# Attention scores kept negated, so that one minimum reduction gives the softmax shift, with the vector engine's per-slot work reordered

A Trainium2 kernel in raw Bass, reviewed for correctness before it was run.

## The reference

~~~python
import math
import jax, jax.numpy as jnp
from jax import lax
import numpy as np
D_MODEL = 1024
BATCH = 1
SEQ = 1024
DEPTH = 2
DEC_BATCH = 1
DEC_SEQ = 64
PAST_LEN = 256
CHUNK = 64
Q_BLOCK = 128
N_EVEN = (DEPTH + 1) // 2
N_ODD = DEPTH // 2
HEAD_DIM = 64
H_A = 4
DK_A = HEAD_DIM
DV_A = 2 * HEAD_DIM
H_B = 8
DK_B = HEAD_DIM
H_C = D_MODEL // HEAD_DIM
C_PAST_CHUNKS = 8
C_BAND_PAST = C_PAST_CHUNKS * CHUNK
REL_CLIP = 256
D_FF = 4 * D_MODEL
NORM_EPS = 1e-6
A_QK = H_A * 2 * DK_A
A_V = H_A * DV_A
B_QK = H_B * DK_B
D_IN_EVEN = 2 * A_QK + A_V + 3 * B_QK + H_B
D_MIX = A_V + B_QK
NEG_INF = -1e30
kernel_name = 'hybrid_streaming_encoder_step'
def rmsnorm(x, g):
    xf = x.astype(jnp.float32)
    y = xf * lax.rsqrt(jnp.mean(xf * xf, axis=-1, keepdims=True) + NORM_EPS)
    return (y * g.astype(jnp.float32)).astype(x.dtype)
def alibi_slopes():
    return 2.0 ** (-8.0 * jnp.arange(1, H_A + 1, dtype=jnp.float32) / H_A)
def diff_attention(q, k, v, q_pos, k_pos, lam):
    s = jnp.einsum('bqhmd,bkhmd->bmhqk', q, k).astype(jnp.float32) * (DK_A ** -0.5)
    dist = jnp.abs(q_pos[:, None] - k_pos[None, :]).astype(jnp.float32)
    bias = -alibi_slopes()[:, None, None] * dist
    visible = (k_pos[None, :] // CHUNK) <= (q_pos[:, None] // CHUNK)
    p = jax.nn.softmax(jnp.where(visible, s + bias, NEG_INF), axis=-1)
    w = p[:, 0] - lam * p[:, 1]
    return jnp.einsum('bhqk,bkhd->bqhd', w.astype(v.dtype), v)
def forgetting_attention(q, k, v, cum_q, cum_k, q_pos, k_pos):
    s = jnp.einsum('bqhd,bkhd->bhqk', q, k).astype(jnp.float32) * (DK_B ** -0.5)
    decay = jnp.swapaxes(cum_q, 1, 2)[..., :, None] - jnp.swapaxes(cum_k, 1, 2)[..., None, :]
    visible = k_pos[None, :] <= q_pos[:, None]
    p = jax.nn.softmax(jnp.where(visible, s + decay, NEG_INF), axis=-1)
    return jnp.einsum('bhqk,bkhd->bqhd', p.astype(v.dtype), v)
def chunk_band_attention(q, k, v, q_pos, k_pos, table):
    s = jnp.einsum('bqhd,bkhd->bhqk', q, k).astype(jnp.float32) * (HEAD_DIM ** -0.5)
    rel = jnp.clip(q_pos[:, None] - k_pos[None, :], -REL_CLIP, REL_CLIP) + REL_CLIP
    bias = table.astype(jnp.float32)[:, rel]
    qc = q_pos[:, None] // CHUNK
    kc = k_pos[None, :] // CHUNK
    visible = (k_pos[None, :] >= 0) & (kc <= qc) & (kc >= qc - C_PAST_CHUNKS)
    p = jax.nn.softmax(jnp.where(visible, s + bias, NEG_INF), axis=-1)
    return jnp.einsum('bhqk,bkhd->bqhd', p.astype(v.dtype), v)
def diff_lambda(lq1, lk1, lq2, lk2, lam_init):
    f = jnp.float32
    return (jnp.exp(jnp.sum(lq1.astype(f) * lk1.astype(f)))
            - jnp.exp(jnp.sum(lq2.astype(f) * lk2.astype(f))) + lam_init)
def even_project(h, w_in, b_f):
    B, T, _ = h.shape
    z = h @ w_in
    cuts = np.cumsum([A_QK, A_QK, A_V, B_QK, B_QK, B_QK]).tolist()
    qa, ka, va, qb, kb, vb, fz = jnp.split(z, cuts, axis=-1)
    qa = qa.reshape(B, T, H_A, 2, DK_A)
    ka = ka.reshape(B, T, H_A, 2 * DK_A)
    va = va.reshape(B, T, H_A, DV_A)
    qb = qb.reshape(B, T, H_B, DK_B)
    kb = kb.reshape(B, T, H_B, DK_B)
    vb = vb.reshape(B, T, H_B, DK_B)
    logf = jax.nn.log_sigmoid(fz.astype(jnp.float32) + b_f.astype(jnp.float32))
    return qa, ka, va, qb, kb, vb, logf
def even_merge(oa, ob, subln_g, lam_init, w_out):
    B, T = oa.shape[:2]
    oa = rmsnorm(oa, subln_g) * (1.0 - lam_init)
    o = jnp.concatenate([oa.reshape(B, T, A_V), ob.reshape(B, T, B_QK)], axis=-1)
    return o @ w_out
def even_mixer_prompt(h, w_in, b_f, lam, subln_g, lam_init, w_out):
    B, T, _ = h.shape
    qa, ka, va, qb, kb, vb, logf = even_project(h, w_in, b_f)
    cum = jnp.cumsum(logf, axis=1)
    pos = jnp.arange(T, dtype=jnp.int32)
    ka5 = ka.reshape(B, T, H_A, 2, DK_A)
    def block(i):
        start = i * Q_BLOCK
        q_pos = start + jnp.arange(Q_BLOCK, dtype=jnp.int32)
        oa = diff_attention(lax.dynamic_slice_in_dim(qa, start, Q_BLOCK, axis=1), ka5, va, q_pos, pos, lam)
        ob = forgetting_attention(lax.dynamic_slice_in_dim(qb, start, Q_BLOCK, axis=1), kb, vb,
                                  lax.dynamic_slice_in_dim(cum, start, Q_BLOCK, axis=1), cum, q_pos, pos)
        return oa, ob
    oa, ob = lax.map(block, jnp.arange(T // Q_BLOCK, dtype=jnp.int32))
    oa = jnp.moveaxis(oa, 0, 1).reshape(B, T, H_A, DV_A)
    ob = jnp.moveaxis(ob, 0, 1).reshape(B, T, H_B, DK_B)
    return even_merge(oa, ob, subln_g, lam_init, w_out), (ka, va, kb, vb, logf)
def even_mixer_sample(h, c_ka, c_va, c_kb, c_vb, c_logf, w_in, b_f, lam, subln_g, lam_init, w_out):
    B, T, _ = h.shape
    P = c_ka.shape[1]
    qa, ka, va, qb, kb, vb, logf = even_project(h, w_in, b_f)
    ka_all = jnp.concatenate([c_ka, ka], axis=1).reshape(B, P + T, H_A, 2, DK_A)
    va_all = jnp.concatenate([c_va, va], axis=1)
    kb_all = jnp.concatenate([c_kb, kb], axis=1)
    vb_all = jnp.concatenate([c_vb, vb], axis=1)
    cum = jnp.cumsum(jnp.concatenate([c_logf.astype(jnp.float32), logf], axis=1), axis=1)
    q_pos = P + jnp.arange(T, dtype=jnp.int32)
    k_pos = jnp.arange(P + T, dtype=jnp.int32)
    oa = diff_attention(qa, ka_all, va_all, q_pos, k_pos, lam)
    ob = forgetting_attention(qb, kb_all, vb_all, cum[:, P:], cum, q_pos, k_pos)
    return even_merge(oa, ob, subln_g, lam_init, w_out), (ka, va, kb, vb, logf)
def odd_project(h, w_in):
    B, T, _ = h.shape
    q, k, v = jnp.split(h @ w_in, 3, axis=-1)
    return (q.reshape(B, T, H_C, HEAD_DIM), k.reshape(B, T, H_C, HEAD_DIM), v.reshape(B, T, H_C, HEAD_DIM))
def odd_mixer_prompt(h, w_in, table, w_out):
    B, T, _ = h.shape
    q, k, v = odd_project(h, w_in)
    pad = ((0, 0), (C_BAND_PAST, 0), (0, 0), (0, 0))
    kp = jnp.pad(k, pad)
    vp = jnp.pad(v, pad)
    band = C_BAND_PAST + CHUNK
    def chunk_fn(c):
        start = c * CHUNK
        q_pos = start + jnp.arange(CHUNK, dtype=jnp.int32)
        k_pos = start - C_BAND_PAST + jnp.arange(band, dtype=jnp.int32)
        return chunk_band_attention(lax.dynamic_slice_in_dim(q, start, CHUNK, axis=1),
                                    lax.dynamic_slice_in_dim(kp, start, band, axis=1),
                                    lax.dynamic_slice_in_dim(vp, start, band, axis=1),
                                    q_pos, k_pos, table)
    o = lax.map(chunk_fn, jnp.arange(T // CHUNK, dtype=jnp.int32))
    o = jnp.moveaxis(o, 0, 1).reshape(B, T, D_MODEL)
    W = min(C_BAND_PAST, T)
    return o @ w_out, (k[:, T - W:], v[:, T - W:])
def odd_mixer_sample(h, c_k, c_v, past_len, w_in, table, w_out):
    B, T, _ = h.shape
    W = c_k.shape[1]
    q, k, v = odd_project(h, w_in)
    k_all = jnp.concatenate([c_k, k], axis=1)
    v_all = jnp.concatenate([c_v, v], axis=1)
    q_pos = past_len + jnp.arange(T, dtype=jnp.int32)
    k_pos = past_len - W + jnp.arange(W + T, dtype=jnp.int32)
    o = chunk_band_attention(q, k_all, v_all, q_pos, k_pos, table).reshape(B, T, D_MODEL)
    return o @ w_out, (k_all[:, T:], v_all[:, T:])
def squared_relu_mlp(h, w_up, w_down):
    u = jax.nn.relu(h @ w_up)
    return (u * u) @ w_down
def setup_inputs(seed: int = 0) -> dict:
    key = jax.random.key(seed)
    ks = jax.random.split(key, 32)
    def nrm(k, shape, scale=1.0):
        return scale * jax.random.normal(k, shape, jnp.float32)
    w_c = min(C_BAND_PAST, PAST_LEN)
    return {
        'x_prompt': nrm(ks[0], (BATCH, SEQ, D_MODEL)),
        'x_sample': nrm(ks[1], (DEC_BATCH, DEC_SEQ, D_MODEL)),
        'cache_a_k': nrm(ks[2], (N_EVEN, DEC_BATCH, PAST_LEN, H_A, 2 * DK_A)),
        'cache_a_v': nrm(ks[3], (N_EVEN, DEC_BATCH, PAST_LEN, H_A, DV_A)),
        'cache_b_k': nrm(ks[4], (N_EVEN, DEC_BATCH, PAST_LEN, H_B, DK_B)),
        'cache_b_v': nrm(ks[5], (N_EVEN, DEC_BATCH, PAST_LEN, H_B, DK_B)),
        'cache_b_logf': jax.nn.log_sigmoid(2.0 + nrm(ks[6], (N_EVEN, DEC_BATCH, PAST_LEN, H_B), 0.5)),
        'cache_c_k': nrm(ks[7], (N_ODD, DEC_BATCH, w_c, H_C, HEAD_DIM)),
        'cache_c_v': nrm(ks[8], (N_ODD, DEC_BATCH, w_c, H_C, HEAD_DIM)),
        'w_in_even': nrm(ks[9], (N_EVEN, D_MODEL, D_IN_EVEN), D_MODEL ** -0.5),
        'b_forget': 2.0 + nrm(ks[10], (N_EVEN, H_B), 0.1),
        'lam_q1': nrm(ks[11], (N_EVEN, DK_A), 0.1),
        'lam_k1': nrm(ks[12], (N_EVEN, DK_A), 0.1),
        'lam_q2': nrm(ks[13], (N_EVEN, DK_A), 0.1),
        'lam_k2': nrm(ks[14], (N_EVEN, DK_A), 0.1),
        'subln_g': 1.0 + nrm(ks[15], (N_EVEN, DV_A), 0.05),
        'w_out_even': nrm(ks[16], (N_EVEN, D_MIX, D_MODEL), D_MIX ** -0.5),
        'w_in_odd': nrm(ks[17], (N_ODD, D_MODEL, 3 * D_MODEL), D_MODEL ** -0.5),
        'rel_bias': nrm(ks[18], (N_ODD, H_C, 2 * REL_CLIP + 1), 0.5),
        'w_out_odd': nrm(ks[19], (N_ODD, D_MODEL, D_MODEL), D_MODEL ** -0.5),
        'g_pre_mix': 1.0 + nrm(ks[20], (DEPTH, D_MODEL), 0.05),
        'g_post_mix': 1.0 + nrm(ks[21], (DEPTH, D_MODEL), 0.05),
        'g_pre_ffn': 1.0 + nrm(ks[22], (DEPTH, D_MODEL), 0.05),
        'g_post_ffn': 1.0 + nrm(ks[23], (DEPTH, D_MODEL), 0.05),
        'w_ffn_up': nrm(ks[24], (DEPTH, D_MODEL, D_FF), D_MODEL ** -0.5),
        'w_ffn_down': nrm(ks[25], (DEPTH, D_FF, D_MODEL), D_FF ** -0.5),
    }
def reference(x_prompt, x_sample, cache_a_k, cache_a_v, cache_b_k, cache_b_v, cache_b_logf,
              cache_c_k, cache_c_v, w_in_even, b_forget, lam_q1, lam_k1, lam_q2, lam_k2,
              subln_g, w_out_even, w_in_odd, rel_bias, w_out_odd, g_pre_mix, g_post_mix,
              g_pre_ffn, g_post_ffn, w_ffn_up, w_ffn_down):
    past_len = cache_b_logf.shape[2]
    xp, xs = x_prompt, x_sample
    even_p, even_s, odd_p, odd_s = [], [], [], []
    for l in range(DEPTH):
        hp = rmsnorm(xp, g_pre_mix[l])
        hs = rmsnorm(xs, g_pre_mix[l])
        if l % 2 == 0:
            e = l // 2
            lam_init = 0.8 - 0.6 * math.exp(-0.3 * l)
            lam = diff_lambda(lam_q1[e], lam_k1[e], lam_q2[e], lam_k2[e], lam_init)
            mp, rp = even_mixer_prompt(hp, w_in_even[e], b_forget[e], lam, subln_g[e], lam_init, w_out_even[e])
            ms, rs = even_mixer_sample(hs, cache_a_k[e], cache_a_v[e], cache_b_k[e], cache_b_v[e], cache_b_logf[e],
                                       w_in_even[e], b_forget[e], lam, subln_g[e], lam_init, w_out_even[e])
            even_p.append(rp)
            even_s.append(rs)
        else:
            o = l // 2
            mp, rp = odd_mixer_prompt(hp, w_in_odd[o], rel_bias[o], w_out_odd[o])
            ms, rs = odd_mixer_sample(hs, cache_c_k[o], cache_c_v[o], past_len, w_in_odd[o], rel_bias[o], w_out_odd[o])
            odd_p.append(rp)
            odd_s.append(rs)
        xp = xp + rmsnorm(mp, g_post_mix[l])
        xs = xs + rmsnorm(ms, g_post_mix[l])
        xp = xp + rmsnorm(squared_relu_mlp(rmsnorm(xp, g_pre_ffn[l]), w_ffn_up[l], w_ffn_down[l]), g_post_ffn[l])
        xs = xs + rmsnorm(squared_relu_mlp(rmsnorm(xs, g_pre_ffn[l]), w_ffn_up[l], w_ffn_down[l]), g_post_ffn[l])
    new_pa_k = jnp.stack([r[0] for r in even_p])
    new_pa_v = jnp.stack([r[1] for r in even_p])
    new_pb_k = jnp.stack([r[2] for r in even_p])
    new_pb_v = jnp.stack([r[3] for r in even_p])
    new_pb_logf = jnp.stack([r[4] for r in even_p])
    new_pc_k = jnp.stack([r[0] for r in odd_p])
    new_pc_v = jnp.stack([r[1] for r in odd_p])
    new_sa_k = jnp.stack([r[0] for r in even_s])
    new_sa_v = jnp.stack([r[1] for r in even_s])
    new_sb_k = jnp.stack([r[2] for r in even_s])
    new_sb_v = jnp.stack([r[3] for r in even_s])
    new_sb_logf = jnp.stack([r[4] for r in even_s])
    new_sc_k = jnp.stack([r[0] for r in odd_s])
    new_sc_v = jnp.stack([r[1] for r in odd_s])
    return (xp, xs, new_pa_k, new_pa_v, new_pb_k, new_pb_v, new_pb_logf, new_pc_k, new_pc_v,
            new_sa_k, new_sa_v, new_sb_k, new_sb_v, new_sb_logf, new_sc_k, new_sc_v)
_drawn_inputs = setup_inputs
def setup_inputs(seed=0):
    import zlib
    import numpy as np
    out = dict(_drawn_inputs(seed))
    spreads = {}
    factors = {}
    for name, (base, spread) in spreads.items():
        noise = np.random.default_rng([zlib.crc32(name.encode()), seed]).standard_normal(out[name].shape)
        drawn = base * np.exp(spread * noise) if base else spread * noise
        out[name] = __import__('jax').numpy.asarray(drawn.astype(out[name].dtype))
    for name, factor in factors.items():
        out[name] = (out[name] * factor).astype(out[name].dtype)
    return out
~~~

## The kernel before

This version passed the check below.

Parts that the change does not touch are left out, as marked.

~~~python
import concourse.bass as bass
from concourse import mybir
from contextlib import ExitStack, contextmanager
P = 128
D_MODEL, D_FF = 1024, 4096
KT_D = D_MODEL // P
N_PROMPT, N_SAMPLE, N_CACHE = 1024, 64, 256
TOK = N_PROMPT + N_SAMPLE
CHUNKS = [(0, 384), (384, 384), (768, 320)]
GROUPS = 8
FF_GROUPS = 8
KCOLS = N_PROMPT + N_CACHE + N_SAMPLE
QCOLS = TOK + 64
C_BAND = 640
SAMPLE = 8
SLOTS = [[7], [6], [5], [4], [3, 2], [1, SAMPLE], [0]]
SLOTS_LAST = [[2], [1], [0], [5], [4], [3], [7], [6], [SAMPLE]]
SLOT_END = {"A": [28, 56, 82, 106, 132, 156, 174, 194, 216],
            "B": [28, 56, 82, 106, 132, 156, 174, 194, 216],
            "C": [26, 50, 72, 94, 122, 150, 170, 192, 216],
            "last": [0, 14, 30, 46, 63, 85, 107, 129, 150, 171, 192]}
VALUES_AT = 4
PRODUCTS = {k: [(t, m) for t in range(9) for m in range(3 * KT_D)] for k in "ABC"}
# ... lines 24 to 31 left out
NEG = -1e30
EPS = 1e-6
LAM_INIT = 0.2
N_MM = 3 * KT_D
# ... lines 36 to 48 left out
class Section:
    def __init__(self, kind, layer, reps, per, units=0, att="", g0=0, proj=False, f=0, last=False, nxt=0):
        self.kind, self.layer, self.reps, self.per = kind, layer, reps, per
        self.units = units
# ... lines 53 to 57 left out
    def until(self, s):
        return sum(len(slot) for slot in self.slots[:max(s, 0)])
    def blocks(self, s):
        return range(self.until(s), self.until(s + 1)) if 0 <= s < len(self.slots) else ()
    def spot(self, k):
# ... lines 63 to 66 left out
    def end(self, name):
        return self.base.get(name, 0) + self.per.get(name, 0) * self.reps
    def pick(self, i, first, per):
        return first if self.reps == 1 else i * per + first
STAGE = [0, 1, 2, 0]
def stage_loads(units):
    return {f"ld{s}": 16 * sum(STAGE[u] == s for u in units) for s in range(3)}
def add(*counts):
    out = {}
    for c in counts:
        for name, v in c.items():
            out[name] = out.get(name, 0) + v
    return out
FROM_ONE = ("S", "ttr", "T", "tA", "tD", "pv", "oe", "oa", "ot", "ost")
def make_sections():
    out = []
    triple, quad = stage_loads(range(3)), stage_loads(range(4))
    def attention(layer, kind, g0, reps, proj):
        per = dict(qkhi=2, qklo=2, S=18, ttr=18, nm=18, ex=18, ri=9, T=10, tA=10, pv=9, oe=9,
                   bias=16 if kind == "A" else 32, vc=16, kst=16, vst=16, evD=9 * proj)
        if kind == "A":
            per.update(tD=1, cs=9, comb=9, ms=9, rs=9, on2=9, ot=9, oa=9)
        else:
            per.update(tD=10, sc=18)
        if kind == "C":
            per.update(cm=1)
        if proj:
            per = add(per, dict(D=9, whi=3, wlo=3, kc=16, ost=16), triple)
        else:
            per = add(per, dict(D=8, evA=8, whi=9, wlo=9, os0=16, os1=16, os2=16, os3=16, ohi=21, olo=21, o7h=3, o7l=3),
                      stage_loads([3]), quad, quad)
# ... lines 98 to 124 left out
SECTIONS, TOTALS, UNITS = make_sections()
def section(kind, layer, last=False):
    return next(s for s in SECTIONS if s.kind == kind and s.layer == layer and (not last or s.last))
NORMS = {0: dict(pre=("pre_mix", 0)), 1: dict(post=("post_mix", 0), pre=("pre_ffn", 0)),
         2: dict(post=("post_ffn", 0), pre=("pre_mix", 1)), 3: dict(post=("post_mix", 1), pre=("pre_ffn", 1)),
         4: dict(post=("post_ffn", 1))}
JOBS = [(n, c, part) for n in range(5)
        for c, part in (((0, "post"), (0, "pre"), (1, "post"), (2, "post"), (1, "pre"), (2, "pre")) if n % 2 else
                        ((0, "post"), (1, "post"), (0, "pre"), (2, "post"), (1, "pre"), (2, "pre"))) if part in NORMS[n]]
GAINS = [(which, layer) for which in ("pre_mix", "post_mix", "pre_ffn", "post_ffn") for layer in (0, 1)]
def nth_of(n, c, part):
    return [j for j in JOBS if j[2] == part].index((n, c, part))
AFTER_OUT = {
# ... lines 138 to 144 left out
AFTER_FF = {
# ... lines 146 to 152 left out
AT_END = {
# ... lines 154 to 158 left out
LAST_TICK = 13
# ... lines 160 to 163 left out
SQUARES = {1: 2 * KT_D, 2: 3 * KT_D, 3: 2 * KT_D, 4: 3 * KT_D}
# ... lines 165 to 170 left out
NORM_ON = 9
NORM_ON_FF = 5
OUT_TICK = 11
def build_program(nc, x_in, w_in, gains_in, subg_in, bf_in, lam_in, kcache, vcache, logf_cache, alibi, rel_bias,
                  ident_in, below_in, above_in, y_out, k_out, v_out, logf_out, vband_out):
    f32, f32r, bf16 = mybir.dt.float32, mybir.dt.float32r, mybir.dt.bfloat16
    ALU, ACT, AX = mybir.AluOpType, mybir.ActivationFunctionType, mybir.AxisListType
    ctx = ExitStack()
    with ctx:
        spot = [-(-nc.sbuf_base // 32) * 32]
        def place(name, offset, shape, dt=f32, size=4):
# ... lines 182 to 184 left out
            return nc.alloc_sbuf_tensor_at(name, shape, dt, offset=offset), offset + -(-size // 32) * 32
        def own(name, shape, dt=f32, size=4):
            t, spot[0] = place(name, spot[0], shape, dt, size)
            return t
        XH, XL = own("XH", [P, 8 * TOK], f32r), own("XL", [P, 8 * TOK], f32r)
        WH = [own(f"WH{s}", [P, 8 * P], f32r) for s in range(4)]
        WL = [own(f"WL{s}", [P, 8 * P], f32r) for s in range(4)]
        WS = [own(f"WS{s}", [P, 8 * P]) for s in range(3)]
        ident, ones = own("ident", [P, P]), own("ones", [P, P])
        below, above = own("below", [P, 192], bf16, 2), own("above", [P, 192], bf16, 2)
        G = own("G", [P, 8 * KT_D])
        subg, bF, nlam = own("subg", [P, 1]), own("bF", [8, 1]), own("nlam", [P, 1])
        RB = own("RB", [P, TOK])
        halfpow = own("halfpow", [P, 3])
        factors = own("factors", [P, 6])
        ST, RS = factors[:, 0:3], factors[:, 3:6]
        M, NM, L, RI = (own(n, [P, 8]) for n in ("M", "NM", "L", "RI"))
        stats = own("stats", [P, 14])
        CS, MS, RSO = (stats[:, 4 * n:4 * n + 4] for n in range(3))
        hold = stats[:, 12:13]
        r, xb = spot[0], 8 * TOK * 4
        XRES, _ = place("XRES", r, [P, 8 * TOK])
        U, _ = place("U", r, [P, 8 * TOK], f32r)
        ACC, z = place("ACC", r + xb, [P, 8 * TOK])
        QT, z1 = place("QT", z, [P, TOK])
        KT, z1 = place("KT", z1, [P, KCOLS])
        VT, z1 = place("VT", z1, [P, TOK])
        TU, z2 = place("TU", z, [P, 2, 384])
        TS, _ = place("TS", z2, [P, 2, 384])
        SQ, z1 = place("SQ", z1, [P, 2, 384])
        OC0, _ = place("OC0", z, [P, KT_D * CHUNKS[0][1]])
        PSO = RB
# ... lines 217 to 230 left out
        ZF, _ = place("ZF", f0, [8, KCOLS])
        FA, _ = place("FA", f0 + KCOLS * 4, [8, KCOLS])
# ... lines 233 to 238 left out
        NC, _ = place("NC", f0 - KCOLS * 4, [8, KCOLS])
        RB0, _ = place("RB0", z + (TOK + KCOLS + 384) * 4, [16, 513])
        RB1, _ = place("RB1", z + (2 * TOK + KCOLS) * 4, [16, 768])
        x_scr = [nc.dram_tensor(f"x_scr{n}", (P, 8 * TOK), f32).ap() for n in range(3)]
        o_scr = nc.dram_tensor("o_scr", (GROUPS, P, TOK), f32).ap()
        nc_scr = nc.dram_tensor("nc_scr", (8, KCOLS), f32).ap()
        rel_t = nc.dram_tensor("rel_scr", (16, 768), f32)
        toep_scr = nc.dram_tensor("toep_scr", (16, P, C_BAND), f32).ap()
        ps = ctx.enter_context(nc.psum_tensor("ps", [P, 8, 512], f32))
        def semaphore(name):
            return ctx.enter_context(nc.semaphore("s_" + name))
        names = ("D evA evD "
                 "ld0 ld1 ld2 whi wlo "
                 "qkhi qklo kc vc kst vst bias cm "
                 "S ttr nm ex ri sc cs comb "
                 "T tA tD pv oe "
                 "ms rs on2 ot oa "
                 "ost os0 os1 os2 os3 ohi olo o7h o7l "
                 "uhi um uu").split()
        sem = {n: semaphore(n) for n in names}
        sem.update({n: semaphore(n) for n in (
            "x0h xi0 xi1 xi2 evG zz sq0 red xl0 xl1 xl2 xst0 xst1 xst2 "
            "sqo sum sqx tr ps sta st pw dg rb rbc gn ym ya yst xs xu hh hl").split()})
        sem.update({n: semaphore(n) for n in "gain const pad ones fz fabs fexp flog fl flogf fscan fst fnc lamdot lamexp lam rbias rel rels toep vb".split()})
        block = ctx.enter_context(nc.Block())
        def wait(eng, name, value):
            if not isinstance(value, int) or value > 0:
# ... lines 266 to 302 left out
        def _(sp):
            def load_unit(sec, i, k, u, prev):
                n = sec.pick(i, sec.loaded + k, sec.per["wlo"])
                wait(sp, "wlo", sec.pick(i, sec.loaded + k - prev + 1, sec.per["wlo"]))
                sp.dma_start(WS[STAGE[u]][:, :], w_in[n, :, :]).then_inc(sem[f"ld{STAGE[u]}"], 16)
            def load_quad(sec, i, k, units=4):
# ... lines 309 to 545 left out
        def _(act):
# ... lines 547 to 551 left out
            def norm(n, c, what):
                w = CHUNKS[c][1]
                h = int(what[-1]) if what[-1].isdigit() else 0
                if what == "pre_rb":
                    j = JOBS.index((n, c, "pre"))
                    act.wait_ge(sem["rb"], j + 1)
                    act.copy(RB[:, CHUNKS[c][0]:CHUNKS[c][0] + w], ps[:, 6 + j % 2, 0:w]).then_inc(sem["rbc"], 1)
                    return
                if what.endswith("dg"):
# ... lines 561 to 596 left out
            norm(0, 0, "pre_sq1")
            hi_unit(first, None, 3, 3, 2, 0)
            norm(0, 1, "pre_hi0")
            norm(0, 1, "pre_hi1")
            norm(0, 1, "pre_sq0")
            norm(0, 1, "pre_sq1")
            norm(0, 2, "pre_hi0")
            norm(0, 2, "pre_hi1")
            norm(0, 0, "pre_rb")
            norm(0, 2, "pre_sq0")
            norm(0, 2, "pre_sq1")
            act.wait_ge(sem["rbias"], 16)
            act.copy(RB1[:, 383:767], RB0[:, 129:513][:, ::-1]).then_inc(sem["rel"], 1)
            act.copy(RB1[:, 767:768], RB0[:, 128:129]).then_inc(sem["rel"], 1)
            act.copy(RB1[:, 0:383], RB0[:, 512:513].to_broadcast([16, 383])).then_inc(sem["rel"], 1)
            norm(0, 1, "pre_rb")
            norm(0, 2, "pre_rb")
            act.wait_ge(sem["const"], 80)
            for sec in SECTIONS:
                if sec.kind == "T0":
                    if sec.layer == 0:
                        hi_unit(sec, None, 0, 0, 1, sec.at(None, "D", 9))
                        act.wait_ge(sem["lamdot"], 2)
                        act.activation(LP[:, :], LP[:, :], ACT.Exp).then_inc(sem["lamexp"], 1)
                        act.wait_ge(sem["fabs"], 1)
                        act.activation(FA[:, 0:TOK], FA[:, 0:TOK], ACT.Exp, scale=-1.0).then_inc(sem["fexp"], 1)
                        act.wait_ge(sem["fexp"], 1)
                        act.activation(FA[:, 0:TOK], FA[:, 0:TOK], ACT.Ln, bias=1.0).then_inc(sem["flog"], 1)
                    for s in range(9 if sec.layer == 1 else 0):
                        if s in (6, 7):
                            hi_unit(sec, None, s - 6, s - 6, 1, sec.at(None, "D", s + 1))
                        norm_at(2, NORM_ON + s)
                elif sec.kind == "ATT":
                    kind = sec.att
                    if sec.g0 % GROUPS == 0:
                        norms_over(act, sec)
                        act.wait_ge(sem["lam"], 1)
                        act.wait_ge(sem["evD"], sec.base["evD"] - 2)
                        act.copy(Qh[:, 0:TOK], QT[:, :]).then_inc(sem["qkhi"], 1)
                        act.wait_ge(sem["evD"], sec.base["evD"] - 1)
                        act.wait_ge(sem["kc"], sec.base["kc"])
                        before = SECTIONS[SECTIONS.index(sec) - 1]
                        act.copy(Kh[:, :], KT[:, :]).then_inc(sem["qkhi"], 1)
                        if sec.layer == 0:
                            hi_unit(before, None, 1, 1, 1, before.at(None, "D", 10))
                        hi_unit(before, None, 2, 2, 1, before.at(None, "D", 9 if sec.layer else 11))
                    with runs(act, sec) as i:
                        def exps(k, m):
                            (s, j), n = sec.spot(k), block_of(kind, sec.order[k])[2]
                            q, weights = 4 * (s % 2) + 2 * j + m, PR[:, s % 2, m, 512 * j:512 * j + n]
                            act.wait_ge(sem["nm"], sec.at(i, "nm", 2 * k + m + 1))
                            act.activation(weights, weights, ACT.Exp, bias=NM[:, q:q + 1], accum_out=L[:, q:q + 1])\
                                .then_inc(sem["ex"], 1)
                        def empty_turned(k):
                            act.wait_ge(sem["T"], sec.at(i, "T", k + 2))
                            if k == 0:
                                act.wait_ge(sem["fscan"], 2)
                                act.wait_ge(sem["fst"], 32)
                            for dst, src in turned(kind, sec.order[k], sec.spot(k)[1], 0):
                                ins = act.copy(dst, src)
                            ins.then_inc(sem["tA"], 1)
                        def empty_output(k):
                            act.wait_ge(sem["ot"], sec.at(i, "ot", sec.until(sec.spot(k)[0] + 1)))
                            if k == 0:
# ... lines 661 to 664 left out
                        def output_hi(c, o):
                            n = 1 + c if c else o // 6
                            act.wait_ge(sem[f"os{n}"], sec.at(i, f"os{n}", 16))
                            act.copy(ct(XH, c, o), ct(XL, c, o).bitcast(f32)).then_inc(sem["ohi"], 1)
                        def last_output_hi(c):
                            t0, w = CHUNKS[c]
                            act.wait_ge(sem["oe"], sec.at(i, "oe", 3 * (c + 1)))
                            act.wait_ge(sem["D"], sec.at(i, "D"))
                            act.copy(ct(XH, c, 7), OT[:, t0:t0 + w]).then_inc(sem["o7h"], 1)
                        def empty_step(t):
                            act.wait_ge(sem["D"], sec.at(i, "D", t + 1))
                            if t == 0:
                                act.wait_ge(sem["qklo"], sec.at(i, "qklo", 2))
                                act.wait_ge(sem["kst"], sec.at(i, "kst", 16))
                                act.wait_ge(sem["vst"], sec.at(i, "vst", 16))
                            act.copy(oc0(t), ps[:, (0, 1, 7)[t % 3], 0:CHUNKS[0][1]]).then_inc(sem["evA"], 1)
                        def empty_steps(s, late):
                            p0, turn_at, p1 = slot_products("last", s)
# ... lines 683 to 690 left out
                        def values():
                            act.wait_ge(sem["T"], sec.at(i, "T", 1))
                            act.copy(V[0:N_SAMPLE, SAMPLE + 2, :], ps[0:N_SAMPLE, 1, 0:P])
                            act.copy(V[:, 0:4, :].rearrange("p t q -> p (t q)"), ps[:, 6, :]).then_inc(sem["tA"], 1)
                        for s in range(len(sec.slots) + 2):
                            if s == 0 and not sec.proj:
# ... lines 697 to 785 left out
        def _(dve):
            def norm(n, c, what):
# ... lines 788 to 817 left out
                elif (n, c) == (4, 2) and step in ("m0", "a0", "m1", "a1"):
# ... lines 819 to 823 left out
                    if step[0] == "m":
                        for k1 in (k, k + 2):
                            acc = ct(ACC, c, k1, 2).rearrange("p (k w) -> p k w", k=2)
                            dve.tensor_tensor(acc, acc, ps[:, 6 + j % 2:7 + j % 2, 0:w].to_broadcast([P, 2, w]), ALU.mult).then_inc(sem["ym"], 1)
                            dve.wait_ge(sem["ym"], k1 // 2 + 1)
                            dve.tensor_tensor(ct(ACC, c, k1, 2), ct(ACC, c, k1, 2), ct(XH, c, k1, 2).bitcast(f32), ALU.add).then_inc(sem["ya"], 1)
                elif n == 4 and step in ("m0", "m1"):
                    h = int(step[1])
                    dve.wait_ge(sem["rb"], j + 1)
                    dve.wait_ge(sem["gn"], 24 + 8 * c + 4 * h + 4)
                    acc = ct(ACC, c, 4 * h, 4).rearrange("p (k w) -> p k w", k=4)
                    dve.tensor_tensor(acc, acc, ps[:, 6 + j % 2:7 + j % 2, 0:w].to_broadcast([P, 4, w]), ALU.mult).then_inc(sem["xs"], 1)
                elif n == 4 and step in ("a0", "a1"):
                    h, k0 = int(step[1]), nth_of(n, c, "post")
                    dve.wait_ge(sem["xs"], 2 * k0 + h + 1)
                    dve.wait_ge(sem[f"xl{c}"], 16 * n)
                    dve.tensor_tensor(ct(ACC, c, 4 * h, 4), ct(ACC, c, 4 * h, 4), ct(XH, c, 4 * h, 4).bitcast(f32), ALU.add).then_inc(sem["xu"], 1)
                elif step in ("x0", "x1"):
                    h, k0 = int(step[1]), nth_of(n, c, "post")
# ... lines 843 to 857 left out
                    dve.wait_ge(sem[f"xl{c}"], 16 * n)
                    dve.tensor_tensor(ct(XRES, c, 4 * h, 4), ct(XRES, c, 4 * h, 4), ct(ACC, c, 4 * h, 4), ALU.add).then_inc(sem["xu"], 1)
                elif step in ("lo", "lo0", "lo1"):
                    for h in range(2) if step == "lo" else (int(step[2]),):
                        dve.wait_ge(sem["hh"], 2 * nth_of(n, c, "pre") + h + 1)
                        for k in range(4 * h, 4 * h + 4):
                            ins = dve.scalar_tensor_tensor(out=ct(XL, c, k), in0=ct(XRES, c, k), scalar=gain(NORMS[n]["pre"], k),
                                                           in1=ct(XH, c, k).bitcast(f32), op0=ALU.mult, op1=ALU.subtract)
                        ins.then_inc(sem["hl"], 1)
            def norm_at(n, tick):
                for c, what in norm_pieces("dve", n, tick, tick + 1):
                    norm(n, c, what)
            def scaled(n, c):
                dve.wait_ge(sem["rbc"], nth_of(n, c, "pre") + 1)
            def empty_qkv(c, u, bank):
                t0, w = CHUNKS[c]
                if u == 0:
                    dve.scalar_tensor_tensor(out=QT[:, t0:t0 + w], in0=bank[:, 0:w], scalar=0.125, in1=RB[:, t0:t0 + w],
                                             op0=ALU.mult, op1=ALU.mult).then_inc(sem["evD"], 1)
                elif u == 1 and c < 2:
                    dve.tensor_tensor(KT[:, t0:t0 + w], bank[:, 0:w], RB[:, t0:t0 + w], ALU.mult).then_inc(sem["evD"], 1)
                elif u == 1:
                    dve.tensor_tensor(KT[:, t0:N_PROMPT], bank[:, 0:N_PROMPT - t0], RB[:, t0:N_PROMPT], ALU.mult)
                    dve.tensor_tensor(KT[:, N_PROMPT + N_CACHE:], bank[:, N_PROMPT - t0:w], RB[:, N_PROMPT:TOK], ALU.mult)\
                        .then_inc(sem["evD"], 1)
                else:
                    dve.tensor_tensor(VT[:, t0:t0 + w], bank[:, 0:w], RB[:, t0:t0 + w], ALU.mult).then_inc(sem["evD"], 1)
            for name in ("ttr", "tD", "oe"):
                dve.nop().then_inc(sem[name], 1)
            dve.wait_ge(sem["gain"], 16)
            def low_weights(n, u):
                dve.wait_ge(sem["whi"], n + 1)
                wait(dve, "wlo", n)
                dve.tensor_tensor(WL[u][:, :], WS[STAGE[u]][:, :], WH[u][:, :].bitcast(f32), ALU.subtract).then_inc(sem["wlo"], 1)
            def statistics(c, what):
                for step in what.split():
# ... lines 894 to 907 left out
            statistics(2, "lo")
            dve.tensor_scalar(subg[:, :], subg[:, :], 1.0 - LAM_INIT, None, ALU.mult).then_inc(sem["lam"], 1)
            for sec in SECTIONS:
                if sec.kind == "T0" and sec.layer == 0:
                    def empty_start(s):
# ... lines 913 to 916 left out
                        if s % 4:
                            if s == 7:
                                dve.wait_ge(sem["rel"], 3)
                            empty_qkv(c, s % 4 - 1, ps[:, s % 6, :])
                        else:
# ... lines 922 to 952 left out
                    for t0, t1, to in ((0, N_PROMPT, 0), (N_PROMPT, TOK, N_PROMPT + N_CACHE)):
                        dve.scalar_tensor_tensor(out=LF[:, to:to + t1 - t0], in0=ZF[:, t0:t1], scalar=0.0, in1=FA[:, t0:t1],
                                                 op0=ALU.min, op1=ALU.subtract).then_inc(sem["flogf"], 1)
                elif sec.kind == "T0":
                    def empty_next(*steps):
# ... lines 958 to 974 left out
                elif sec.kind == "ATT":
                    kind = sec.att
                    def low_queries(n):
                        dve.wait_ge(sem["qkhi"], n)
                        dve.tensor_tensor(Ql[:, 0:TOK], QT[:, :], Qh[:, 0:TOK].bitcast(f32), ALU.subtract).then_inc(sem["qklo"], 1)
                    def low_keys(n):
                        dve.wait_ge(sem["qkhi"], n)
                        dve.tensor_tensor(Kl[:, :], KT[:, :], Kh[:, :].bitcast(f32), ALU.subtract).then_inc(sem["qklo"], 1)
                    if sec.g0 % GROUPS == 0:
                        norms_over(dve, sec)
# ... lines 985 to 994 left out
                        if sec.layer == 0:
                            dve.wait_ge(sem["rels"], 16)
                    with runs(dve, sec) as i:
                        def scores(k, m):
                            _, _, n, b0 = block_of(kind, sec.order[k])
                            s, j = sec.spot(k)
                            q, bank = 4 * (s % 2) + 2 * j + m, 2 + 2 * m + j
                            dve.wait_ge(sem["S"], sec.at(i, "S", 2 * k + m + 1))
                            dve.memset(hold[:, :], 0.0)
                            nb = banks_of(n)
                            dve.tensor_tensor_reduce(
                                out=PR[:, s % 2, m, 512 * j:512 * j + n].rearrange("p (b w) -> p b w", b=nb), in0=ps[:, bank:bank + nb, 0:n // nb],
                                in1=BIAS[:, 0 if kind == "A" else m, b0:b0 + n].rearrange("p (b w) -> p b w", b=nb), scale=1.0, scalar=-3.0e38,
                                op0=ALU.add, op1=ALU.max, accum_out=M[:, q:q + 1]).then_inc(sem["ttr"], 1)
                            dve.wait_ge(sem["ttr"], sec.at(i, "ttr", 2 * k + m + 1))
                            dve.tensor_scalar(NM[:, q:q + 1], M[:, q:q + 1], -1.0, None, ALU.mult).then_inc(sem["nm"], 1)
                        def empty_turned(k):
                            dve.wait_ge(sem["T"], sec.at(i, "T", k + 2))
                            if k == 0:
                                dve.wait_ge(sem["fst"], 32)
                            for dst, src in turned(kind, sec.order[k], sec.spot(k)[1], 1):
                                ins = dve.tensor_copy(dst, src)
                            ins.then_inc(sem["tD"], 1)
                        def empty_output(k):
                            s, j = sec.spot(k)
                            dve.wait_ge(sem["pv"], sec.at(i, "pv", sec.until(s + 1)))
                            q, o, e = 4 * (s % 2) + 2 * j, 2 * P * j, 2 * (s % 2) + j
                            if kind != "A":
                                if k == 0:
                                    dve.wait_ge(sem["ost"], sec.at(i, "ost"))
                                cols = queries(kind, sec.order[k])
                                dve.tensor_copy(OT[:, cols], ps[:, 6, o:o + cols.stop - cols.start]).then_inc(sem["oe"], 1)
                                return
                            on = ON[:, e, :]
                            if s >= 2:
                                dve.wait_ge(sem["ot"], sec.at(i, "ot", sec.until(s - 1)))
                            else:
                                wait(dve, "ot", sec.at(i, "ot"))
                            dve.wait_ge(sem["ri"], sec.at(i, "ri", k + 1))
                            dve.tensor_scalar(on, ps[:, 6, o:o + P], RI[:, q:q + 1], None, ALU.mult).then_inc(sem["oe"], 1)
                            dve.wait_ge(sem["oe"], sec.at(i, "oe", k + 1))
                            dve.tensor_tensor_reduce(out=SQ[:, 0, 0:P], in0=on, in1=on, scale=1.0 / P, scalar=EPS,
                                                     op0=ALU.mult, op1=ALU.add, accum_out=MS[:, e:e + 1]).then_inc(sem["ms"], 1)
                        def sums(k):
                            (s, j), n = sec.spot(k), block_of(kind, sec.order[k])[2]
                            q, e = 4 * (s % 2) + 2 * j, 2 * (s % 2) + j
                            weights = [PR[:, s % 2, m, 512 * j:512 * j + n] for m in range(2)]
                            dve.wait_ge(sem["ex"], sec.at(i, "ex", 2 * k + 2))
                            dve.reciprocal(RI[:, q:q + 2], L[:, q:q + 2]).then_inc(sem["ri"], 1)
                            dve.wait_ge(sem["ri"], sec.at(i, "ri", k + 1))
                            if kind != "A":
                                for m in range(2):
                                    dve.tensor_scalar(weights[m], weights[m], RI[:, q + m:q + m + 1], None, ALU.mult).then_inc(sem["sc"], 1)
                            else:
                                dve.scalar_tensor_tensor(out=CS[:, e:e + 1], in0=L[:, q:q + 1], scalar=RI[:, q + 1:q + 2],
                                                         in1=nlam[:, 0:1], op0=ALU.mult, op1=ALU.mult).then_inc(sem["cs"], 1)
                                dve.wait_ge(sem["cs"], sec.at(i, "cs", k + 1))
                                dve.scalar_tensor_tensor(out=weights[0], in0=weights[1], scalar=CS[:, e:e + 1], in1=weights[0],
                                                         op0=ALU.mult, op1=ALU.add).then_inc(sem["comb"], 1)
                        def empty_dense(t):
                            u, c = t // 3, t % 3
                            dve.wait_ge(sem["D"], sec.at(i, "D", t + 1))
                            if u == 0:
                                dve.wait_ge(sem["qkhi"], sec.at(i, "qkhi", 1))
                            elif u == 1:
                                dve.wait_ge(sem["qkhi"], sec.at(i, "qkhi", 2))
                                dve.wait_ge(sem["kst"], sec.at(i, "kst", 16))
                            else:
# ... lines 1063 to 1067 left out
                            s, j = sec.spot(k)
                            e = 2 * (s % 2) + j
                            dve.tensor_scalar(ON[:, e, :], ON[:, e, :], RSO[:, e:e + 1], None, ALU.mult)\
                                .then_inc(sem["on2"], 1)
                        def low_unit(u):
                            n = sec.pick(i, sec.loaded + u, sec.per["wlo"])
                            dve.wait_ge(sem["whi"], n + 1)
                            dve.wait_ge(sem["wlo"], n)
                            dve.tensor_tensor(WL[u][:, :], WS[u][:, :], WH[u][:, :].bitcast(f32), ALU.subtract).then_inc(sem["wlo"], 1)
                        dve.wait_ge(sem["bias"], sec.at(i, "bias", sec.per["bias"]))
                        if kind == "C":
                            for m in range(2):
                                dve.memset(BIAS[0:64, m, C_BAND - 64:C_BAND], NEG)
                                ins = dve.memset(BIAS[64:P, m, 0:64], NEG)
                            ins.then_inc(sem["cm"], 1)
                            dve.wait_ge(sem["cm"], sec.at(i, "cm", 1))
                        for s in range(len(sec.slots) + 2):
                            if s < len(sec.slots):
                                wait(dve, "T", sec.at(i, "T", 1 + sec.until(s - 1) if s >= 2 else 0))
                            for k in sec.blocks(s):
                                scores(k, 0)
                                scores(k, 1)
                            if s == 0:
                                dve.wait_ge(sem["T"], sec.at(i, "T", 1))
                                dve.tensor_copy(V[:, 4:8, :].rearrange("p t q -> p (t q)"), ps[:, 7, :]).then_inc(sem["tD"], 1)
                                for o in () if sec.proj else range(3):
                                    dve.wait_ge(sem["ohi"], sec.at(i, "ohi", o + 1))
                                    dve.tensor_tensor(ct(XL, 0, o), ct(XL, 0, o).bitcast(f32), ct(XH, 0, o).bitcast(f32), ALU.subtract)\
                                        .then_inc(sem["olo"], 1)
                            for k in sec.blocks(s - 2):
                                empty_output(k)
                            for k in sec.blocks(s):
                                sums(k)
                            if kind != "A":
                                for k in sec.blocks(s - 1):
                                    empty_turned(k)
                            if sec.g0 == 0 and s == 0:
                                dve.wait_ge(sem["flogf"], 2)
                                dve.wait_ge(sem["zz"], 1)
                                for t0, t1 in ((0, N_PROMPT), (N_PROMPT, KCOLS)):
                                    dve.tensor_tensor_scan(NC[:, t0:t1], ZZ[:, t0:t1], LF[:, t0:t1], 0.0, ALU.add, ALU.subtract)\
                                        .then_inc(sem["fscan"], 1)
                            if not sec.proj and s in (4, 7, 10):
                                c = (s - 4) // 3
                                t0, w = CHUNKS[c]
                                dve.wait_ge(sem["o7h"], sec.at(i, "o7h", c + 1))
                                dve.tensor_tensor(ct(XL, c, 7), OT[:, t0:t0 + w], ct(XH, c, 7).bitcast(f32), ALU.subtract)\
                                    .then_inc(sem["o7l"], 1)
                            if kind == "A":
                                for k in sec.blocks(s - 2):
                                    normed(k)
                            if sec.proj and s == 6:
                                low_unit(0)
# ... lines 1121 to 1127 left out
                elif sec.kind == "OUT":
                    dve.wait_ge(sem["sq0"], 2 * (sec.layer + 1))
                    for k in (4, 2, 1):
                        wait(dve, "red", 3 * sec.layer + (0, 2, 1, 0, 0)[k])
                        out = ct(ACC, 0, 0, k) if k > 1 else PSO[:, 0:CHUNKS[0][1]]
                        dve.tensor_tensor(out, ct(ACC, 0, 0, k), ct(ACC, 0, k, k), ALU.add).then_inc(sem["red"], 1)
                    for t in range(16):
                        norm_at(1 + 2 * sec.layer, t - OUT_TICK)
                        if t >= 12:
                            low_weights(sec.loaded + t - 8, t - 12)
                elif sec.kind == "FF":
                    with runs(dve, sec) as i:
                        for t in range(12):
# ... lines 1141 to 1148 left out
                            dve.scalar_tensor_tensor(out=TU[:, t % 2, 0:w], in0=ps[:, t % 6, 0:w], scalar=0.0, in1=RB[:, o:o + w],
                                                     op0=ALU.max, op1=ALU.mult).then_inc(sem["evD"], 1)
                            dve.wait_ge(sem["evD"], sec.at(i, "evD", t + 1))
                            dve.tensor_tensor(TS[:, t % 2, 0:w], TU[:, t % 2, 0:w], TU[:, t % 2, 0:w], ALU.mult).then_inc(sem["um"], 1)
                            dve.wait_ge(sem["um"], sec.at(i, "um", t + 1))
                            dve.wait_ge(sem["uhi"], sec.at(i, "uhi", t + 1))
# ... lines 1155 to 1445 left out
def kernel(**inputs):
# ... lines 1447 to 1473 left out
    units += [columns(wo, s * D_MODEL + j * P) for j in range(8) for s in range(3)]
    units += 2 * [columns(a["w_out_odd"][0], o * P) for o in range(8)] + mlp_units(a["w_ffn_up"][1], a["w_ffn_down"][1])
    assert len(units) == UNITS
    gains = np.concatenate([a["g_" + which][layer].reshape(KT_D, P).T for which, layer in GAINS], axis=1)
    def k_tiles(cache, n):
        return cache.reshape(N_CACHE, n, P).transpose(1, 2, 0)
    def v_tiles(cache, n):
        return cache.reshape(2, P, n, P).transpose(2, 1, 0, 3)
    kcache = np.concatenate([k_tiles(a["cache_a_k"][0, 0], 4), k_tiles(a["cache_b_k"][0, 0], 4), k_tiles(a["cache_c_k"][0, 0], 8)])
    vcache = np.concatenate([v_tiles(a["cache_a_v"][0, 0], 4), v_tiles(a["cache_b_v"][0, 0], 4), v_tiles(a["cache_c_v"][0, 0], 8)])
    q, k = np.arange(P)[:, None], np.arange(1024)[None, :] - (1024 - P)
    dist = np.where(k // 64 <= q // 64, -np.abs(q - k).astype(np.float32), 0)
    alibi = np.stack([np.where(k // 64 <= q // 64, dist * 2.0 ** (-8.0 * (h + 1) / 4), NEG) for h in range(4)]).astype(np.float32)
    under = np.tile(np.arange(192)[None, :] <= np.arange(64, P)[:, None], (2, 1))
    below = under.astype(ml_dtypes.bfloat16)
    above = np.where(under, 0, NEG).astype(ml_dtypes.bfloat16)
    x = np.concatenate([a["x_prompt"][0], a["x_sample"][0]])
    arrays = dict(
        x_in=feature_major(x), w_in=np.concatenate(units), gains_in=gains, subg_in=a["subln_g"][0].reshape(P, 1),
        bf_in=a["b_forget"][0].reshape(8, 1), lam_in=np.concatenate([a[n] for n in ("lam_q1", "lam_k1", "lam_q2", "lam_k2")]),
        kcache=kcache, vcache=vcache, logf_cache=a["cache_b_logf"][0, 0].T, alibi=alibi, rel_bias=a["rel_bias"][0],
        ident_in=np.eye(P, dtype=np.float32), below_in=below, above_in=above)
    outputs = dict(y_out=(P, 8 * TOK), k_out=(16, P, KCOLS), v_out=(16, P, TOK), logf_out=(8, TOK), vband_out=(8, P, 2, P))
    nc = bacc.Bacc("TRN2", target_bir_lowering=False, num_devices=1)
    args = {}
    for name, v in arrays.items():
        arrays[name] = v = np.ascontiguousarray(v)
        args[name] = nc.dram_tensor(name, v.shape, mybir.dt.from_np(v.dtype), kind="ExternalInput").ap()
    for name, shape in outputs.items():
        args[name] = nc.dram_tensor(name, shape, mybir.dt.float32, kind="ExternalOutput").ap()
# ... lines 1504 to 1522 left out
~~~

## The change

The scores are produced with the opposite sign: queries are scaled by -0.125, and the ALiBi, forget-gate, relative-position and mask biases are all negated. A minimum reduction then yields the negative row maximum directly in `NM`, so buffer `M`, semaphore `nm` and one vector instruction per score tile disappear. The scalar engine recovers the weights as `exp(-x + NM)`. For the B and C heads the vector engine also empties turned weights before it normalises the next slot, so the tensor engine gets its PSUM back sooner.

~~~diff
--- before.py
+++ after.py
@@ -81,9 +81,9 @@
 def make_sections():
     out = []
     triple, quad = stage_loads(range(3)), stage_loads(range(4))
     def attention(layer, kind, g0, reps, proj):
-        per = dict(qkhi=2, qklo=2, S=18, ttr=18, nm=18, ex=18, ri=9, T=10, tA=10, pv=9, oe=9,
+        per = dict(qkhi=2, qklo=2, S=18, ttr=18, ex=18, ri=9, T=10, tA=10, pv=9, oe=9,
                    bias=16 if kind == "A" else 32, vc=16, kst=16, vst=16, evD=9 * proj)
         if kind == "A":
             per.update(tD=1, cs=9, comb=9, ms=9, rs=9, on2=9, ot=9, oa=9)
         else:
@@ -197,9 +197,9 @@
         RB = own("RB", [P, TOK])
         halfpow = own("halfpow", [P, 3])
         factors = own("factors", [P, 6])
         ST, RS = factors[:, 0:3], factors[:, 3:6]
-        M, NM, L, RI = (own(n, [P, 8]) for n in ("M", "NM", "L", "RI"))
+        NM, L, RI = (own(n, [P, 8]) for n in ("NM", "L", "RI"))
         stats = own("stats", [P, 14])
         CS, MS, RSO = (stats[:, 4 * n:4 * n + 4] for n in range(3))
         hold = stats[:, 12:13]
         r, xb = spot[0], 8 * TOK * 4
@@ -249,9 +249,9 @@
             return ctx.enter_context(nc.semaphore("s_" + name))
         names = ("D evA evD "
                  "ld0 ld1 ld2 whi wlo "
                  "qkhi qklo kc vc kst vst bias cm "
-                 "S ttr nm ex ri sc cs comb "
+                 "S ttr ex ri sc cs comb "
                  "T tA tD pv oe "
                  "ms rs on2 ot oa "
                  "ost os0 os1 os2 os3 ohi olo o7h o7l "
                  "uhi um uu").split()
@@ -605,11 +605,11 @@
             norm(0, 0, "pre_rb")
             norm(0, 2, "pre_sq0")
             norm(0, 2, "pre_sq1")
             act.wait_ge(sem["rbias"], 16)
-            act.copy(RB1[:, 383:767], RB0[:, 129:513][:, ::-1]).then_inc(sem["rel"], 1)
-            act.copy(RB1[:, 767:768], RB0[:, 128:129]).then_inc(sem["rel"], 1)
-            act.copy(RB1[:, 0:383], RB0[:, 512:513].to_broadcast([16, 383])).then_inc(sem["rel"], 1)
+            act.activation(RB1[:, 383:767], RB0[:, 129:513][:, ::-1], ACT.Copy, scale=-1.0).then_inc(sem["rel"], 1)
+            act.activation(RB1[:, 767:768], RB0[:, 128:129], ACT.Copy, scale=-1.0).then_inc(sem["rel"], 1)
+            act.activation(RB1[:, 0:383], RB0[:, 512:513].to_broadcast([16, 383]), ACT.Copy, scale=-1.0).then_inc(sem["rel"], 1)
             norm(0, 1, "pre_rb")
             norm(0, 2, "pre_rb")
             act.wait_ge(sem["const"], 80)
             for sec in SECTIONS:
@@ -643,10 +643,10 @@
                     with runs(act, sec) as i:
                         def exps(k, m):
                             (s, j), n = sec.spot(k), block_of(kind, sec.order[k])[2]
                             q, weights = 4 * (s % 2) + 2 * j + m, PR[:, s % 2, m, 512 * j:512 * j + n]
-                            act.wait_ge(sem["nm"], sec.at(i, "nm", 2 * k + m + 1))
-                            act.activation(weights, weights, ACT.Exp, bias=NM[:, q:q + 1], accum_out=L[:, q:q + 1])\
+                            act.wait_ge(sem["ttr"], sec.at(i, "ttr", 2 * k + m + 1))
+                            act.activation(weights, weights, ACT.Exp, bias=NM[:, q:q + 1], scale=-1.0, accum_out=L[:, q:q + 1])\
                                 .then_inc(sem["ex"], 1)
                         def empty_turned(k):
                             act.wait_ge(sem["T"], sec.at(i, "T", k + 2))
                             if k == 0:
@@ -871,9 +871,9 @@
                 dve.wait_ge(sem["rbc"], nth_of(n, c, "pre") + 1)
             def empty_qkv(c, u, bank):
                 t0, w = CHUNKS[c]
                 if u == 0:
-                    dve.scalar_tensor_tensor(out=QT[:, t0:t0 + w], in0=bank[:, 0:w], scalar=0.125, in1=RB[:, t0:t0 + w],
+                    dve.scalar_tensor_tensor(out=QT[:, t0:t0 + w], in0=bank[:, 0:w], scalar=-0.125, in1=RB[:, t0:t0 + w],
                                              op0=ALU.mult, op1=ALU.mult).then_inc(sem["evD"], 1)
                 elif u == 1 and c < 2:
                     dve.tensor_tensor(KT[:, t0:t0 + w], bank[:, 0:w], RB[:, t0:t0 + w], ALU.mult).then_inc(sem["evD"], 1)
                 elif u == 1:
@@ -1003,12 +1003,10 @@
                             dve.memset(hold[:, :], 0.0)
                             nb = banks_of(n)
                             dve.tensor_tensor_reduce(
                                 out=PR[:, s % 2, m, 512 * j:512 * j + n].rearrange("p (b w) -> p b w", b=nb), in0=ps[:, bank:bank + nb, 0:n // nb],
-                                in1=BIAS[:, 0 if kind == "A" else m, b0:b0 + n].rearrange("p (b w) -> p b w", b=nb), scale=1.0, scalar=-3.0e38,
-                                op0=ALU.add, op1=ALU.max, accum_out=M[:, q:q + 1]).then_inc(sem["ttr"], 1)
-                            dve.wait_ge(sem["ttr"], sec.at(i, "ttr", 2 * k + m + 1))
-                            dve.tensor_scalar(NM[:, q:q + 1], M[:, q:q + 1], -1.0, None, ALU.mult).then_inc(sem["nm"], 1)
+                                in1=BIAS[:, 0 if kind == "A" else m, b0:b0 + n].rearrange("p (b w) -> p b w", b=nb), scale=1.0, scalar=3.0e38,
+                                op0=ALU.add, op1=ALU.min, accum_out=NM[:, q:q + 1]).then_inc(sem["ttr"], 1)
                         def empty_turned(k):
                             dve.wait_ge(sem["T"], sec.at(i, "T", k + 2))
                             if k == 0:
                                 dve.wait_ge(sem["fst"], 32)
@@ -1076,10 +1074,10 @@
                             dve.tensor_tensor(WL[u][:, :], WS[u][:, :], WH[u][:, :].bitcast(f32), ALU.subtract).then_inc(sem["wlo"], 1)
                         dve.wait_ge(sem["bias"], sec.at(i, "bias", sec.per["bias"]))
                         if kind == "C":
                             for m in range(2):
-                                dve.memset(BIAS[0:64, m, C_BAND - 64:C_BAND], NEG)
-                                ins = dve.memset(BIAS[64:P, m, 0:64], NEG)
+                                dve.memset(BIAS[0:64, m, C_BAND - 64:C_BAND], -NEG)
+                                ins = dve.memset(BIAS[64:P, m, 0:64], -NEG)
                             ins.then_inc(sem["cm"], 1)
                             dve.wait_ge(sem["cm"], sec.at(i, "cm", 1))
                         for s in range(len(sec.slots) + 2):
                             if s < len(sec.slots):
@@ -1095,18 +1093,18 @@
                                     dve.tensor_tensor(ct(XL, 0, o), ct(XL, 0, o).bitcast(f32), ct(XH, 0, o).bitcast(f32), ALU.subtract)\
                                         .then_inc(sem["olo"], 1)
                             for k in sec.blocks(s - 2):
                                 empty_output(k)
-                            for k in sec.blocks(s):
-                                sums(k)
                             if kind != "A":
                                 for k in sec.blocks(s - 1):
                                     empty_turned(k)
+                            for k in sec.blocks(s):
+                                sums(k)
                             if sec.g0 == 0 and s == 0:
                                 dve.wait_ge(sem["flogf"], 2)
                                 dve.wait_ge(sem["zz"], 1)
                                 for t0, t1 in ((0, N_PROMPT), (N_PROMPT, KCOLS)):
-                                    dve.tensor_tensor_scan(NC[:, t0:t1], ZZ[:, t0:t1], LF[:, t0:t1], 0.0, ALU.add, ALU.subtract)\
+                                    dve.tensor_tensor_scan(NC[:, t0:t1], ZZ[:, t0:t1], LF[:, t0:t1], 0.0, ALU.add, ALU.add)\
                                         .then_inc(sem["fscan"], 1)
                             if not sec.proj and s in (4, 7, 10):
                                 c = (s - 4) // 3
                                 t0, w = CHUNKS[c]
@@ -1482,12 +1480,12 @@
     kcache = np.concatenate([k_tiles(a["cache_a_k"][0, 0], 4), k_tiles(a["cache_b_k"][0, 0], 4), k_tiles(a["cache_c_k"][0, 0], 8)])
     vcache = np.concatenate([v_tiles(a["cache_a_v"][0, 0], 4), v_tiles(a["cache_b_v"][0, 0], 4), v_tiles(a["cache_c_v"][0, 0], 8)])
     q, k = np.arange(P)[:, None], np.arange(1024)[None, :] - (1024 - P)
     dist = np.where(k // 64 <= q // 64, -np.abs(q - k).astype(np.float32), 0)
-    alibi = np.stack([np.where(k // 64 <= q // 64, dist * 2.0 ** (-8.0 * (h + 1) / 4), NEG) for h in range(4)]).astype(np.float32)
+    alibi = -np.stack([np.where(k // 64 <= q // 64, dist * 2.0 ** (-8.0 * (h + 1) / 4), NEG) for h in range(4)]).astype(np.float32)
     under = np.tile(np.arange(192)[None, :] <= np.arange(64, P)[:, None], (2, 1))
     below = under.astype(ml_dtypes.bfloat16)
-    above = np.where(under, 0, NEG).astype(ml_dtypes.bfloat16)
+    above = np.where(under, 0, -NEG).astype(ml_dtypes.bfloat16)
     x = np.concatenate([a["x_prompt"][0], a["x_sample"][0]])
     arrays = dict(
         x_in=feature_major(x), w_in=np.concatenate(units), gains_in=gains, subg_in=a["subln_g"][0].reshape(P, 1),
         bf_in=a["b_forget"][0].reshape(8, 1), lam_in=np.concatenate([a[n] for n in ("lam_q1", "lam_k1", "lam_q2", "lam_k2")]),
~~~

## The check

The check is the build for the chip, then a run in the instruction-level simulator with its race detector on. The run must end, and the outputs must be finite and agree with the reference within bounds. The ways it can end:

A. it passes
B. a data race: two accesses to the same memory (SBUF, PSUM or DRAM) that nothing orders, a PSUM bank conflict among them
C. a semaphore race: a wait that different increments can meet, or an increment or clear that is not ordered with a wait and can change what the wait sees
D. deadlock or hang: instructions wait on each other for ever, whether the build finds the cycle, the simulator stops, or the run times out
E. NaN or inf turns up in an output or on the way
F. wrong values: finite, but they differ from the reference by more than the check allows
G. a read of memory that was never written or still holds another tile's data, or an access out of bounds
H. the build refuses the kernel: no space, an operand or instruction that the hardware rules do not allow, or a check of the builder such as low-precision accumulation
I. the chip stops the program with an error

## The review, before the run

**Sign, term by term.** A softmax over s+b needs every addend of `PR` negated.
- Queries: `scalar=-0.125` is in `empty_qkv`, whose `evD` increments gate the `Qh` copy. No output holds queries.
- A: `alibi = -np.stack(...).astype(...)` negates the finished array, so masked cells are +1e30.
- B: the scan was state - LF = -cum; with `ALU.add, ALU.add` it is +cum. The per-row `cum_q` cancels in softmax. `above` becomes 0/+1e30 and `below` stays 0/1, which suits a multiply-and-add mask.
- C: all three pieces of `RB1` take `scale=-1.0`, and both corner memsets use `-NEG`.

With PR = -(s+b), the minimum is -max and `exp(-PR + NM)` = exp(s+b-max). Masked cells give exp(-1e30) = 0. The seed 3.0e38 is finite and above 1e30. Negation is exact in fp32, and the high/low split should mirror. A hidden use of `NEG` or a second query evacuation would break this; the visible structure suggests neither.

**`nm` replaced by `ttr`.** `NM` is now the accumulator output of the instruction that increments `ttr`, so `act.wait_ge(sem["ttr"], sec.at(i, "ttr", 2 * k + m + 1))` covers both `PR` and `NM`. The count is the one the deleted vector wait used, including the initial nop increment (`FROM_ONE`). Still 18 per trip. All visible increments come from the vector engine in program order. `ex` already has waits at intermediate counts while the same engine may add later ones, so this is not a new semaphore pattern.

**Reuse of NM, L, RI and PR.** The index uses s % 2. Before slot s the vector engine waits `1 + sec.until(s - 1)` on `T`, which covers the transposes of slot s-2. Those follow `sc` or `comb`, which follow `ex`. The exps of slot s-2 are therefore done before `NM` or `PR` is rewritten. L is rewritten only after a `ttr` that follows the old reciprocal.

**The reordering (kinds B and C only).** `empty_turned` for slot s-1 waits `T` at k+2. Those transposes need `sc` of slot s-1, from the previous step, and at most `ttr` of slot s, already issued. Nothing visible makes them need `sums(s)`, so there is no cycle. `empty_output(s-2)` with its `pv` wait still comes first, so the turned-weight buffer is not overwritten while the tensor engine reads it. Losing the `ex` wait before `tD` lets the vector and scalar copies overlap more. The helper's last argument, 0 or 1, splits the source between the engines, most likely by head and hence by bank; the body is hidden.

**The removed self-wait: the place of least trust.** The deleted `dve.wait_ge(sem["ttr"], ...)` also separated successive `dve.memset(hold[:, :], 0.0)` instructions. Now `scores(k, 0)` and `scores(k, 1)` write `hold` with only an `S` wait between, and that need not follow the first memset. This is a write after a write on one in-order engine, with no visible reader. The Trainium skill's VectorE page warns about same-engine read-after-write, which this is not. A detector demanding a semaphore for every same-engine overlap would object. Across slots, the `ex` wait in `sums` orders the memsets. The tiles' `PR` and `NM` regions are disjoint.

**Build.** No visible use of `M` or `nm` remains, and freeing 32 bytes per partition keeps alignment. ACT Copy with an immediate scale is ordinary; the skill's ScalarE page describes scale as part of the activation. A `min` accumulator is an untried operand choice.

**Uninitialised reads.** `NM` is written whole for each q before its exp. Query padding is unchanged.

Chances: A 76%, B 10%, C 2%, D 3%, E 1%, F 4%, G 1%, H 3%, I 0%.

Forecast: A

## The result

The version failed with a data race.

~~~text
RaceCondition: Single-core race (core 0)
WRITE(stats_76) without proper synchronization with prior op WRITE(stats_76) which is DVE instruction #80, but this WRITE is only synchronized with DVE instructions through #78.
Prior Instruction I-3924 : DVE Memset wait:S[s_S]>=2 out=[dt.float32@stats_76_set+12:[[14, 128], [1, 1]]] mode=Const constant=0 
Current Instruction I-3927 : DVE Memset wait:S[s_S]>=3 out=[dt.float32@stats_76_set+12:[[14, 128], [1, 1]]] mode=Const constant=0 
~~~

## The repair

A later version passed the same check. Against the failing version:

~~~diff
--- before.py
+++ after.py
@@ -993,18 +993,19 @@
                         low_weights(sec.loaded - 2, 1)
                         low_weights(sec.loaded - 1, 2)
                         if sec.layer == 0:
                             dve.wait_ge(sem["rels"], 16)
                     with runs(dve, sec) as i:
                         def scores(k, m):
                             _, _, n, b0 = block_of(kind, sec.order[k])
                             s, j = sec.spot(k)
                             q, bank = 4 * (s % 2) + 2 * j + m, 2 + 2 * m + j
+                            dve.wait_ge(sem["ttr"], sec.at(i, "ttr", 2 * k + m))
                             dve.wait_ge(sem["S"], sec.at(i, "S", 2 * k + m + 1))
                             dve.memset(hold[:, :], 0.0)
                             nb = banks_of(n)
                             dve.tensor_tensor_reduce(
                                 out=PR[:, s % 2, m, 512 * j:512 * j + n].rearrange("p (b w) -> p b w", b=nb), in0=ps[:, bank:bank + nb, 0:n // nb],
                                 in1=BIAS[:, 0 if kind == "A" else m, b0:b0 + n].rearrange("p (b w) -> p b w", b=nb), scale=1.0, scalar=3.0e38,
                                 op0=ALU.add, op1=ALU.min, accum_out=NM[:, q:q + 1]).then_inc(sem["ttr"], 1)
                         def empty_turned(k):
                             dve.wait_ge(sem["T"], sec.at(i, "T", k + 2))
~~~

## Why

**The bytes.** The message names `stats_76` at element offset 12, one element on each of 128 partitions with a row of 14. That is `hold = stats[:, 12:13]` of `stats = own("stats", [P, 14])`. The only visible writer is `dve.memset(hold[:, :], 0.0)` in `scores`. Both instructions in the message are such memsets.

**Which trips.** Each memset carries the wait `sec.at(i, "S", 2 * k + m + 1)`. `S` stands in `FROM_ONE`. With a count that starts at 1, k=0, m=0 gives 2 and k=0, m=1 gives 3. These are the two waits printed, so the pair is the adjacent calls `scores(k, 0)` and `scores(k, 1)` for the first block of the first attention section. The lines that apply `FROM_ONE` are left out, but the numbers fit.

**What ordered them before.** In the version that passed, each call ran in this order:
- the memset;
- `tensor_tensor_reduce`, which increments `ttr`;
- `dve.wait_ge(sem["ttr"], sec.at(i, "ttr", 2 * k + m + 1))`;
- the `tensor_scalar` that wrote `NM`.

The wait was there so that `M` could be read. It also held the vector engine until the reduction had finished, and the memset stands before that reduction. The next memset was therefore ordered after it.

**What the change did.** It deleted the `tensor_scalar` and, with it, the wait. The second memset now waits only on `S`. That semaphore tells of score matmuls, and the scores for m=1 do not depend on the memset for m=0. The detector follows completion through semaphores. By the message, the second memset is synchronized with vector work only through #78, while the earlier memset is #80, so two writes to the same bytes are unordered.

From the second slot on, the `ex` wait in `sums` orders the first memset of a slot after the previous slot, because `ex` follows `ttr`. In the code shown, the exposed pairs lie inside a slot: m=0 to m=1 of each block, and block to block where a slot holds two, as in `[3, 2]`. The message reports only the first pair.

**The repair.** It adds `dve.wait_ge(sem["ttr"], sec.at(i, "ttr", 2 * k + m))` in front of the `S` wait.
- For k=0, m=0 the target is the starting count, which the initial nop supplies in the first section.
- For k=0, m=1 it is one more, the completion of the first reduction.

Every call so waits for the reduction of the call before, and hence for its memset. It cannot block for ever, because it asks only for increments that stand earlier on the same engine. It is a real completion wait, so it restores the lost order and does not hide the access from the detector.

**What has nothing to do with it.** The repaired version differs from the failing one by that line alone and passed. That clears the negated queries, biases, masks and scan, the `min` accumulator, the exponential that waits on `ttr`, and the new order of `empty_turned` and `sums`.

**Not settled.** The purpose of the memset is not visible. Dropping it, or giving each call within a slot a column of its own, might remove the overlap too; neither was run. A column for each m would not be enough where a slot holds two blocks. What instruction #79 is, and which semaphore path reaches #78, cannot be read from the message.

## On a chip

Probably no harm: both memsets write the constant 0.0 to the same bytes, and no visible line reads `hold`, so either order leaves the same value. This rests on the code shown; the same-engine stale data that the Trainium skill's VectorE page reports as measured come from a read after a write, not from this. No chip run is shown.

## The review in hindsight

The review found the very pair: the deleted wait "also separated successive `dve.memset(hold[:, :], 0.0)` instructions". It also saw that the `S` wait between them "need not follow the first memset". It chose A all the same and left B at 10%.

The step that went wrong is "This is a write after a write on one in-order engine, with no visible reader." That weighs harm on a chip, while the check includes a race detector. The forecast took it as likely, without checking, that program order on one engine satisfies the detector for two writes. It even wrote down the contrary case, "A detector demanding a semaphore for every same-engine overlap would object", and did not test it against the code.

The code gave evidence. The vector engine waits on its own semaphores throughout: on `ri`, `oe`, `cs` and, before the change, `ttr`, before it reads its own results. `low_unit` waits `dve.wait_ge(sem["wlo"], n)` on earlier subtractions, its own among them, although it reads none of their output. A kernel written that way suggests that program order alone may not satisfy the detector. With the case definition of a race as accesses "that nothing orders", the pair with no semaphore path was a concrete finding that no line closed.

The sign tracing, the `ttr` counts and the reordering were judged correctly, as the one-line repair shows.

## What to carry to other kernels

When a change deletes a semaphore wait together with the instruction it served, list every buffer that the wait ordered, scratch cells written on each call included, and name the wait that now covers each one. The race detector here does not accept program order on the vector engine as order between two writes of the same bytes; it wants a path through a completion. Of an engine's own earlier work, a wait on another engine's semaphore covers no more than what that other engine had waited for, directly or through others, before the increment. Judge harm on the chip and the verdict of the detector as separate questions.
